# A change to a kernel

A Trainium2 kernel in raw Bass. Each change is traced through the code before it is run; then its result is given, and at the end why.

## The inputs

From the reference program:

~~~python
D_MODEL = 1024
BATCH = 1
SEQ = 512
DEPTH = 2
GRID_W = 64
CTX_LEN = 256
N_MIXERS = 2
GLA_HEADS = 4
GLA_DK = D_MODEL // 2
GLA_DV = D_MODEL
GLA_DK_HEAD = GLA_DK // GLA_HEADS
GLA_DV_HEAD = GLA_DV // GLA_HEADS
GLA_LOW_RANK = 16
GLA_GATE_NORM = 16.0
GLA_CHUNK = 64
ROPE_BASE = 10000.0
NA_HEADS = 16
NA_HEAD_DIM = D_MODEL // NA_HEADS
NA_KH = 8
NA_KW = 16
D_FF = 2816
CONV_W = 3
EPS = 1e-6
MLA_HEADS = 8
QK_NOPE_DIM = 64
QK_ROPE_DIM = 32
QK_HEAD_DIM = QK_NOPE_DIM + QK_ROPE_DIM
V_HEAD_DIM = 64
Q_LORA_RANK = 384
KV_LORA_RANK = 256
ROPE_THETA = 10000.0
Q_BLOCK = 128
RWKV_HEAD_DIM = 64
RWKV_HEADS = 4
RWKV_WIDTH = RWKV_HEADS * RWKV_HEAD_DIM
DECAY_LORA = 64
AAA_LORA = 64
GATE_LORA = 128
MV_LORA = 32
GN_EPS = 64e-5
CONV_WIDTH = 256
CONV_K = 3
D_FF_2 = 4 * D_MODEL
N_BRANCH = 3
NORM_EPS = 1e-6
GATE_COLS = N_BRANCH * D_MODEL
MLA_COLS = Q_LORA_RANK + KV_LORA_RANK + QK_ROPE_DIM
RWKV_COLS = 3 * RWKV_WIDTH + DECAY_LORA + AAA_LORA + GATE_LORA
def setup_inputs(seed=0):
    out = dict(first_inputs(seed))
    for name, value in second_inputs(seed + 1).items():
        if name != "x":
            out[name + "_2"] = value
    return out
def setup_inputs(seed=0):
    import zlib
    import numpy as np
    out = dict(_drawn_inputs(seed))
    spreads = {}
    factors = {'norm1_g': 4.235,
     'norm2_g': 4.04,
     'ffn_conv_b': 6.329,
     'gla_a_b': 3.822,
     'gla_norm_g': 7.955,
     'na_rpb': 8.0,
     'mla_q_a_norm_2': 8.0,
     'mla_kv_a_norm_2': 6.423,
     'mla_q_norm_2': 8.0,
     'mla_k_norm_2': 8.0,
     'rwkv_w2_2': 5.763,
     'rwkv_a0_2': 4.202,
     'rwkv_k_k_2': 2.858,
     'rwkv_k_a_2': 2.706,
     'rwkv_ln_w_2': 3.156,
     'rwkv_ln_b_2': 8.0,
     'rwkv_v_mu_2': 3.514,
     'rwkv_v0_2': 7.405}
    for name, (base, spread) in spreads.items():
        noise = np.random.default_rng([zlib.crc32(name.encode()), seed]).standard_normal(out[name].shape)
        drawn = base * np.exp(spread * noise) if base else spread * noise
        out[name] = __import__('jax').numpy.asarray(drawn.astype(out[name].dtype))
    for name, factor in factors.items():
        out[name] = (out[name] * factor).astype(out[name].dtype)
    return out
~~~

## The kernel

This version passes the check below. Parts that the changes do not touch are left out, as marked.

~~~python
import numpy as np
import concourse.bass as bass
import concourse.mybir as mybir
F32 = mybir.dt.float32
I32 = mybir.dt.int32
FR = mybir.dt.float32r
ALU = mybir.AluOpType
ACT = mybir.ActivationFunctionType
AX = mybir.AxisListType
D = 1024
TL, TC = 512, 256
TA = TL + TC
# ... lines 13 to 27 left out
    at, out = 0, {}
# ... lines 29 to 36 left out
    at, out = 0, {}
# ... lines 38 to 51 left out
    def at(self, *key):
        if not key or key[0] is None:
            return None, 0
        if not self.sem:
            return None, 0
        return self.sem[key[0]], self.count[key]
# ... lines 58 to 63 left out
    def then_inc(self, sem, by):
        return self
class Port:
# ... lines 67 to 69 left out
    def up(self, name, *key):
        by = 16 if self.name == "sp" else 1
        assert self.ev.maker.setdefault(name, self.name) == self.name, name
        n = self.n[name] = self.n.get(name, 0) + by
        if key or name not in self.ev.count:
            if self.ev.sem:
                assert n <= self.ev.count[(name,) + key], (name, key)
            else:
                self.ev.count[(name,) + key] = n
        if self.name != "sp":
            self.own = (name, n)
        return self.ev.sem.get(name), by
    def wait_ge(self, sem, n):
        if sem is None or n <= self.seen.get(sem.name, 0):
            return
        self.seen[sem.name] = n
        if self.eng is not None:
            self.eng.wait_ge(sem, n)
# ... lines 88 to 102 left out
    def f(self, o, i, func, bias=0.0, scale=1.0, total=None):
        self.behind()
        return self.eng.activation(o, i, func, bias=bias, scale=scale, accum_out=total) if self.eng else Nothing()
# ... lines 106 to 119 left out
    def cp(self, o, i):
        self.behind()
        return self.eng.tensor_copy(o, i) if self.eng else Nothing()
# ... lines 123 to 145 left out
    for _ in gen:
# ... lines 147 to 150 left out
    def take(self, *key):
        b = self.ids[self.i % len(self.ids)]
        self.i += 1
        self.ev.bank[key] = (b, self.size)
        before = []
        for j in range(b, b + self.size):
            if self.freed.get(j) not in before:
                before.append(self.freed.get(j))
            self.freed[j] = key
        return self.PS[:, 512 * b:512 * (b + self.size)], [x for x in before if x]
def program(nc, T, out, ctx):
    ev = Events()
    at = ev.at
# ... lines 164 to 206 left out
    LAT, CTX, LOW = (TC, TL), (0, TC), (0, TL)
# ... lines 208 to 210 left out
        o, _ = VS[name]
# ... lines 212 to 221 left out
    def banks(ids, size=1):
        return Banks(ev, PS, ids, size, turn["freed"])
    def psum(*key):
        b, size = ev.bank.get(key, (0, 1))
        return PS[:, 512 * b:512 * (b + size)]
# ... lines 227 to 229 left out
        before = turn["used"].get(i)
# ... lines 231 to 255 left out
    class Split:
# ... lines 257 to 267 left out
        def act(self, act, upto):
            for j in range(self.made["act"], min(upto, len(self.specs))):
# ... lines 270 to 273 left out
                act.f(self.view(j, 0), raw((self.name, j), nk * cw), ACT.Copy).then_inc(*act.up("w_hi", self.name, j))
# ... lines 275 to 303 left out
    def emptied(pe, before):
        for x in before:
            pe.wait_ge(*at(*x))
    def square_act(act, st, n, s, seg, z):
        t0, tn = seg
        if n == 0:
            act.f(acc[:, t0:t0 + tn], X[:, n, t0:t0 + tn], ACT.Square, scale=1 / 32).then_inc(*act.up("sq", st, n, s))
        else:
            act.f(sqt[z][:, 0:tn], X[:, n, t0:t0 + tn], ACT.Square, scale=1 / 32).then_inc(*act.up("sq", st, n, s))
    def square_add(e, name, st, n, s, seg, z):
        t0, tn = seg
# ... lines 315 to 327 left out
        for s, (t0, tn) in enumerate(segs):
# ... lines 329 to 334 left out
        for s, (t0, tn) in enumerate(segs):
# ... lines 336 to 355 left out
    def norm_dve(dve, st, segs, gain, shift, lo):
        late, z = [], 0
        def low():
# ... lines 359 to 363 left out
            if shift is not None:
                dve.stt(lo_, y, shift(k, s), hi_.bitcast(F32), ALU.add, ALU.subtract).then_inc(*dve.up("nl", st, k, s))
            else:
                dve.tt(lo_, y, hi_.bitcast(F32), ALU.subtract).then_inc(*dve.up("nl", st, k, s))
# ... lines 368 to 379 left out
    def norm_act(act, st, segs, shift, hi):
        z = 0
        for k in range(8):
            for s, (t0, tn) in enumerate(segs):
# ... lines 384 to 389 left out
                else:
                    act.f(o, y, ACT.Copy).then_inc(*act.up("nh", st, k, s))
# ... lines 392 to 423 left out
    def ada_act(act, i, g0, g1):
        for g in range(g0, g1):
# ... lines 426 to 431 left out
            act.f(arow_[:, :], psum("ada_row", i, g), ACT.Copy).then_inc(*act.up("ada_row", i, g))
# ... lines 433 to 458 left out
    QK = [ga(2 * TA).rearrange("p (w t) -> p w t", w=2) for _ in range(2)]
# ... lines 460 to 471 left out
    S = [[ga(256), ga(256)], [ga(256), ga(256)]]
# ... lines 473 to 505 left out
        for _ in levels(0):
# ... lines 507 to 551 left out
    def gla_sp(sp):
# ... lines 553 to 558 left out
        def project(h):
            stream(sp, ("g_qk", h), ("gla_in_full", "g_full", h, 1, 1), [(W, 0, 8, h * 128, 128), (W, 0, 8, 512 + h * 128, 128)])
            stream(sp, ("g_v", h), ("gla_in_full", "gv_full", h, 5), [(W, 0, 8, 1024 + h * 256, 256)])
# ... lines 562 to 571 left out
    def gla_pe(pe):
        rg = banks(range(8))
# ... lines 574 to 578 left out
        for s, (t0, tn) in enumerate(LC):
# ... lines 580 to 585 left out
        cur = {"rg": rg}
        def project(h):
            wq, wk = slot(("g_qk", h), (8, 128), (8, 128))
            pe.wait_ge(*loaded("g_qk", h))
            for q, wt in enumerate((wq, wk)):
                for s, (t0, tn) in enumerate((CTX, LAT)):
                    o, before = cur["rg"].take("gla_made", "g_in", h, q, s)
                    emptied(pe, before)
                    for k in range(8):
                        t = pe.mm(o[:, 0:tn], wt[:, k, :], H[:, k, t0:t0 + tn], k == 0, k == 7)
                        if k == 7:
                            t.then_inc(*pe.up("gla_in_full", "g_full", h, q, s))
                        if k % 4 == 3:
                            yield
                    yield
                o, before = cur["rg"].take("roped", "rope_u", h, q)
                emptied(pe, before)
                pe.wait_ge(*at("gla_made", "g_in", h, q, 1))
                pe.wait_ge(*at("ld_perm_g"))
                pe.mm(o, permg, QK[h % 2][:, q, TC:TA], True, True).then_inc(*pe.up("gla_in_full", "rope_full", h, q))
                yield
                yield
                yield
            wv, = slot(("g_v", h), (8, 256))
            pe.wait_ge(*loaded("g_v", h))
            for c in range(6):
                o, before = cur["rg"].take("gla_made", "g_v", h, c)
                emptied(pe, before)
                for k in range(8):
                    t = pe.mm(o[:, 0:256], H[:, k, c * 128:c * 128 + 128], wv[:, k, :], k == 0, k == 7)
                t.then_inc(*pe.up("gla_in_full", "gv_full", h, c))
                yield
                yield
# ... lines 619 to 772 left out
        for part, _ in enumerate(gla_run(levels, chunks, inputs, project, gates, ready, back, finish, lambda i, a, b: ada_pe(pe, cur["rg"], i, a, b))):
            cur["rg"] = (banks([6, 7]), banks(range(8)))[part]
        pe.end("gla")
    def gla_act(act):
# ... lines 777 to 790 left out
        def project(h):
            z = h % 2
            for q, scl in enumerate((128 ** -0.5, 1.0)):
                for s, (t0, tn) in enumerate((CTX, LAT)):
                    yield
                    yield
                    act.wait_ge(*at("gla_in_full", "g_full", h, q, s))
                    if h >= 2:
                        act.wait_ge(*at("o_full", h - 2, 0, 5))
                    act.f(QK[z][:, q, t0:t0 + tn], psum("gla_made", "g_in", h, q, s)[:, 0:tn], ACT.Copy,
                          scale=scl).then_inc(*act.up("gla_made", "g_in", h, q, s))
                    yield
                yield
                yield
                yield
            for c in range(6):
                yield
                act.wait_ge(*at("gla_in_full", "gv_full", h, c))
                act.f(VB[z][:, c, :], psum("gla_made", "g_v", h, c)[:, 0:256], ACT.Copy).then_inc(*act.up("gla_made", "g_v", h, c))
                yield
# ... lines 811 to 818 left out
        def gates(h):
# ... lines 820 to 823 left out
            act.f(z2, z2, ACT.Exp, scale=-1.0).then_inc(*act.up("decay_exp", "l0"))
            act.f(z2, z2, ACT.Ln, bias=1.0).then_inc(*act.up("decay_exp", "l0", h))
            z = h % 2
            for d in (1, 0):
# ... lines 828 to 835 left out
                act.f(qe(h, d), B2[z][:, d, :], ACT.Exp, scale=sgn).then_inc(*act.up("decay_exp", "qe", h, d))
                act.f(EL[z][:, d, :], B2[z][:, d, :].rearrange("p (c s) -> p c s", s=CH)[:, :, lst], ACT.Exp,
                      scale=sgn).then_inc(*act.up("decay_exp", "el", h, d))
                act.f(kd(h, d), kd(h, d), ACT.Exp, scale=-sgn).then_inc(*act.up("decay_exp", "kde", h, d))
# ... lines 840 to 844 left out
        def back(h):
            for n, c in enumerate(back_order):
                yield
                if n < 5:
# ... lines 849 to 851 left out
                    act.f(KT[1][n % 2], psum("kt", h, 1, n)[:, 0:128], ACT.Copy).then_inc(*act.up("kt", h, 1, n))
                yield
                if n:
                    cs = slice(c * CH, c * CH + CH)
                    act.wait_ge(*at("o_full", h, 1, n))
                    act.f(O[:, 2 * h:2 * h + 2, cs], psum("o_b", h, n)[:, 0:256].rearrange("p (e t) -> p e t", e=2),
                          ACT.Copy).then_inc(*act.up("o_b", h, n))
                yield
        def levels(k):
            for l in range(LEV + 2):
                if l < LEV:
# ... lines 863 to 865 left out
                    act.f(D_[:, :, 0:hs], D_[:, :, 0:hs], ACT.Exp, scale=-1 / 16).then_inc(*act.up("ex"))
                    act.f(D_[:, :, hs:], D_[:, :, hs:], ACT.Exp, scale=1 / 16).then_inc(*act.up("ex", k, l))
                yield
        def chunks(k):
            h, seg = g_items[k]
            def key(x):
                c = 2 * seg + x
                if c < 5:
# ... lines 874 to 877 left out
                    act.f(KT[0][i % 2], psum("kt", h, 0, c)[:, 0:128], ACT.Copy).then_inc(*act.up("kt", h, 0, c))
# ... lines 879 to 886 left out
        def finish(h):
            for e_ in range(2):
# ... lines 889 to 892 left out
                act.f(hq[e_], O[:, 2 * h + e_, :], ACT.Square, scale=1 / 16).then_inc(*act.up("gla_gated", "fn_sq", h, e_))
            for n, (j, s) in enumerate(f_parts):
# ... lines 895 to 902 left out
                act.f(rtmp[:, 0:tn], psum("gla_normed", "gu", h, j, s)[:, 0:tn], ACT.Tanh, scale=0.5).then_inc(
# ... lines 904 to 913 left out
    def gla_dve(dve):
# ... lines 915 to 925 left out
        for s, (t0, tn) in enumerate(LC):
            dve.wait_ge(*at("decay_full", "t1_full", s))
            dve.cp(T1[0:32, t0:t0 + tn], psum("t1", s)[0:32, 0:tn]).then_inc(*dve.up("t1", s))
        def project(h):
            for q in range(2):
                x = QK[h % 2][:, q, TC:TA]
                for _ in range(6):
                    yield
                yield
                dve.wait_ge(*at("gla_in_full", "rope_full", h, q))
                dve.wait_ge(*at("ld_sin_g"))
                dve.tt(rtmp, psum("roped", "rope_u", h, q), sing, ALU.mult).then_inc(*dve.up("roped", "rope_u", h, q))
                yield
                dve.wait_ge(*at("rope_c", h, q))
                dve.tt(x, x, rtmp, ALU.add).then_inc(*dve.up("roped", "rope", h, q))
                yield
            for c in range(12):
                yield
# ... lines 944 to 980 left out
        def back(h):
            for n, c in enumerate(back_order):
                yield
                yield
                if n < 5:
                    o = psum("st", h, 1, n)[:, 0:256]
                    dve.wait_ge(*at("st_full", h, 1, n))
                    if n == 0:
                        if h:
                            dve.wait_ge(*at("o_full", h - 1, 1, 5))
                        dve.cp(S[1][1], o).then_inc(*dve.up("st", h, 1, n))
# ... lines 992 to 997 left out
        def levels(k):
            h, seg = g_items[k]
            z = h % 2
            b2, qk = B2[z], QK[z]
            for l in range(LEV + 2):
# ... lines 1003 to 1012 left out
                if 1 <= l <= LEV:
# ... lines 1014 to 1019 left out
                    dve.tt(v(KQ[m % 4]), v(qk[:, :, 256 * seg:256 * seg + 256]),
                           Dl[j % 2].rearrange("p (d n s) -> p d n s", d=2, s=2 * hs)[:, :, :, hs:], ALU.mult).then_inc(*dve.up("kq_v", k, j))
                yield
        def chunks(k):
# ... lines 1024 to 1036 left out
            def outputs(x):
# ... lines 1038 to 1041 left out
                if c == 1:
                    dve.cp(ov, src).then_inc(*dve.up("o_f", k, x))
# ... lines 1044 to 1046 left out
                if c < 5:
                    o = psum("st", h, 0, c)[:, 0:256]
                    dve.wait_ge(*at("st_full", h, 0, c))
                    if c == 0:
                        dve.cp(S[0][1], o).then_inc(*dve.up("st", h, 0, c))
# ... lines 1052 to 1092 left out
        run(gla_run(levels, chunks, inputs, project, gates, ready, back, finish, lambda i, a, b: ada_dve(dve, i, a, b)))
        dve.end("gla")
    def gla_pool(pool):
        for n in range(1, 8):
            square_add(pool, "ss_p", "g", n, 1, CTX, 1)
        def project(h):
            for q in range(2):
                x = QK[h % 2][:, q, TC:TA]
                for _ in range(7):
                    yield
                pool.wait_ge(*at("gla_in_full", "rope_full", h, q))
                pool.wait_ge(*at("ld_cos_g"))
                pool.tt(x, x, cosg, ALU.mult).then_inc(*pool.up("rope_c", h, q))
                yield
                yield
            for c in range(12):
                yield
# ... lines 1110 to 1129 left out
        def levels(k):
            h, seg = g_items[k]
            qk = QK[h % 2]
            for l in range(LEV + 2):
                if l < LEV:
# ... lines 1135 to 1140 left out
                    kq_ = bass.AP(qk.tensor, qk.offset + TA + 256 * seg, [list(qk.ap[0]), [-TA, 2], [2 * hs, 128 // hs], [1, hs]])
# ... lines 1142 to 1153 left out
        run(gla_run(levels, chunks, inputs, project, gates, ready, back, finish, ada))
# ... lines 1155 to 1169 left out
        for what, f0, n, nk in ffn_groups(i):
# ... lines 1171 to 1199 left out
        if what in ("out", "down"):
# ... lines 1201 to 1208 left out
    def ffn_pe(pe, i):
        st, segs, rg, split = f"f{i}", ffn_segs(i), banks(range(8)), ffn_split(i)
        for j, (what, f0, n, nk) in enumerate(ffn_groups(i)):
# ... lines 1212 to 1214 left out
            src, ready = {"out": (lambda k, t0, tn: mix_at(i, k, t0, tn), lambda k, s: ("mix_lo", i, k, s)),
                          "down": (Gs, lambda k, s: ("g_lo", st, f0 + k, s))}.get(
                              what, (Hs, lambda k, s: ("nl", st, k, s)))
# ... lines 1218 to 1222 left out
    def ffn_act(act, i):
        st, segs, split = f"f{i}", ffn_segs(i), ffn_split(i)
        act.after("gla" if i == 0 else "na")
        split.act(act, 1)
        for k in range(8):
            for s, (t0, tn) in enumerate(segs):
                act.f(mix_at(i, k, t0, tn)[0], o_at(i, k, t0, tn), ACT.Copy).then_inc(*act.up("mix_hi", i, k, s))
        def squares(j, what, f0, n, st2):
            for t in range(2):
                for s, seg in enumerate(segs):
                    act.wait_ge(*at("x", st, what, f0, n + t, s))
                    k, z = n + t, x_squares(i, n + t, s)
                    if st2 == "fin":
# ... lines 1236 to 1238 left out
                        act.f(c, X[:, k, seg[0]:seg[0] + seg[1]], ACT.Square, scale=V("final_g", k)).then_inc(*act.up("sqg", k))
# ... lines 1240 to 1247 left out
        for j, (what, f0, n, nk) in enumerate(ffn_groups(i)):
# ... lines 1249 to 1254 left out
            for t in range(2):
                for s, (t0, tn) in enumerate(segs):
                    f = f0 + n + t
                    c = fac[f % 2][:, t0:t0 + tn]
                    if what == "gate":
# ... lines 1260 to 1262 left out
                        act.f(c, psum(*freed_by(i, j, what, f0, n)(t, s))[:, 0:tn], ACT.Identity, bias=V(f"conv_b{i}", f),
                              scale=V(f"conv_w{i}_1", f)).then_inc(*act.up("cc", st, f, s))
                        act.wait_ge(*at("cv", st, f, s))
                        act.f(c, c, ACT.Silu).then_inc(*act.up("gs", st, f, s))
                    elif what == "value":
# ... lines 1268 to 1270 left out
                        act.f(Gs(n + t, t0, tn)[0], c, ACT.Copy).then_inc(*act.up("g_hi", st, f, s))
            if what == "out":
                squares(j, what, f0, n, st)
            elif what == "down" and f0 == 16:
                squares(j, what, f0, n, "na" if i == 0 else "fin")
# ... lines 1276 to 1282 left out
    def ffn_dve(dve, i):
        st, segs, split = f"f{i}", ffn_segs(i), ffn_split(i)
        dve.after("gla" if i == 0 else "na")
# ... lines 1286 to 1291 left out
        for j, (what, f0, n, nk) in enumerate(ffn_groups(i)):
# ... lines 1293 to 1321 left out
    def ffn_pool(pool, i):
        st, segs = f"f{i}", ffn_segs(i)
        for st2 in (st, "na" if i == 0 else "fin"):
# ... lines 1325 to 1334 left out
    QT, KTt = [naa(TL) for _ in range(2)], [naa(TA) for _ in range(2)]
    VX = [naa(9 * 128).rearrange("p (c e) -> p c e", c=9) for _ in range(2)]
    Pm = [naa(1024).rearrange("p (h t) -> p h t", h=2) for _ in range(2)]
    PT = [naa(1024).rearrange("p (h c t) -> p h c t", h=2, c=4) for _ in range(2)]
# ... lines 1339 to 1343 left out
    NQK = (("q", 0, LAT), ("k", 1, LAT), ("k", 2, CTX))
# ... lines 1345 to 1349 left out
    def na_turns(project, spread, scores, flip, values):
        run(project(0))
        scores(0)
        for it, (tl, m) in enumerate(na_work):
            if m == 0:
                bg = project(tl + 1) if tl < 7 else iter(())
# ... lines 1356 to 1359 left out
            next(bg, None)
            flip(it)
            next(bg, None)
            next(bg, None)
            values(it)
    def idle(*a):
        pass
    def na_sp(sp):
        W = T["na_w_qkv"][0]
        todo = [(p, tl) for tl in range(8) for p in ("qk", "v")]
        def fetch():
            if todo:
                p, tl = todo.pop(0)
                stream(sp, ("na" + p, tl), ("na_lo", p, tl), [(W, 0, 8, tl * 128, 128), (W, 0, 8, 1024 + tl * 128, 128)]
                       if p == "qk" else [(W, 0, 8, 2048 + tl * 128, 128)])
        for _ in range(4):
# ... lines 1376 to 1386 stand in the diff
                sp.after("f0")
            else:
                sp.wait_ge(*at("na_max", "n_mx", it - 3, 1))
            sp.dma(nbias[it % 3], T["na_bias"][it]).then_inc(*sp.up(f"ld_bias{it % 3}", it))
        na_turns(project, idle, scores, idle, idle)
    def na_pe(pe):
# ... lines 1393 to 1408 stand in the diff
                emptied(pe, before)
                for k in range(8):
                    pe.wait_ge(*at("nl", "na", k, int(t0 == 0)))
                    t = three(o[:, 0:tn], wh, wl, slice(t0, t0 + tn), k)
                    if k == 7:
                        t.then_inc(*pe.up("na_in_full", "n_full", tl, j))
# ... lines 1415 to 1432 stand in the diff
                pe.wait_ge(*at("na_made", "n_vt", tl, 1))
                for c in range(3):
                    v = V_AT[3 * g + c]
                    t = pe.tr(o[:, c * 128:c * 128 + 128], VT[:, v:v + 128], ident)
                t.then_inc(*pe.up("na_in_full", "nvx_full", tl, g))
                yield
                yield
        def scores(it):
# ... lines 1441 to 1448 stand in the diff
                for hf in range(2):
                    rows = slice(64 * hf, 64 * hf + 64)
                    t = pe.mm(o[:, 512 * hf + c:512 * hf + c + 256], QT[u][rows, m * 128:m * 128 + 128], KTt[u][rows, k0:k0 + 256], True, True)
# ... lines 1452 to 1461 stand in the diff
        def values(it):
            tl, m = na_work[it]
            if m == 0:
                _, before = o_ring.take("na_out", tl, 3)
                emptied(pe, before)
            o = PS[:, 512 * 6 + 128 * m:512 * 6 + 128 * m + 128]
            pe.wait_ge(*at("n_pt", it, 1))
            pe.wait_ge(*at("na_made", "n_vx", tl, 2))
            for j, c in enumerate(NV_OF[m]):
                for hf in range(2):
                    t = pe.mm(o[64 * hf:64 * hf + 64, :], VX[tl % 2][:, c, 64 * hf:64 * hf + 64], PT[it % 2][:, hf, j, :], j == 0, j == 3)
            t.then_inc(*pe.up("no_full", it))
        na_turns(project, idle, scores, flip, values)
        pe.end("na")
    def na_act(act):
        act.after("f0")
        def split_act(p, tl):
            o, n = (0, 2048) if p == "qk" else (4096, 1024)
            act.wait_ge(*loaded("na" + p, tl))
            if tl:
                act.wait_ge(*(at("na_in_full", "n_full", tl - 1, 2) if p == "qk" else at("na_in_full", "nv_full", tl - 1, 1)))
            act.f(NF[2][:, o:o + n], raw(("na" + p, tl), n), ACT.Copy).then_inc(*act.up("na_hi", p, tl))
# ... lines 1484 to 1502 stand in the diff
                if tl:
# ... lines 1504 to 1509 stand in the diff
                if tl >= 2:
                    act.wait_ge(*at("no_full", 4 * (tl - 2) + 3))
                act.f(VX[u][:, 3 * g:3 * g + 3, :], psum("na_made", "n_vx", tl, g)[:, 0:384].rearrange("p (c e) -> p c e", c=3),
                      ACT.Copy).then_inc(*act.up("na_made", "n_vx", tl, g))
# ... lines 1514 to 1520 stand in the diff
            for hf in range(2):
                act.f(Pm[z][:, hf, :], o[:, 512 * hf:512 * hf + 512], ACT.Exp, bias=nst[z][:, 2 + hf:3 + hf],
                      total=nst[z][:, 4 + hf:5 + hf]).then_inc(*(act.up("n_ex", it) if hf else act.up("n_ex")))
        na_turns(project, idle, scores, idle, idle)
        act.end("na")
    def na_dve(dve):
        dve.after("f0")
        rstd_dve(dve, "na", LC)
# ... lines 1529 to 1535 stand in the diff
                s = o[:, 512 * hf:512 * hf + 512]
                dve.ttr(s, s, nbias[it % 3][:, 512 * hf:512 * hf + 512], ALU.add, NEG, ALU.max, nst[z][:, hf:hf + 1]).then_inc(*dve.up("na_max", "n_mx", it, hf))
            dve.ts(nst[z][:, 2:4], nst[z][:, 0:2], -1.0, None, ALU.mult, None).then_inc(*dve.up("na_max", "n_mx", it, 2))
        def spread(it):
            z = it % 2
            dve.wait_ge(*at("n_ex", it))
            dve.recip(nst[z][:, 4:6], nst[z][:, 4:6]).then_inc(*dve.up("n_dg"))
            if it >= 2:
                dve.wait_ge(*at("nt_full", it - 2, 1))
            dve.tt(dg[z], bc(ident, 1, 2), bc(nst[z][:, 4:6], 2, 128), ALU.mult).then_inc(*dve.up("n_dg", it))
        def flip(it):
            for hf in range(2):
# ... lines 1548 to 1554 stand in the diff
            o = PS[:, 512 * 6 + 128 * m:512 * 6 + 128 * m + 128].rearrange("p (c r) -> p r c", r=8)
            dve.cp(by_rows(NO[:, tl, :])[:, :, 16 * m:16 * m + 16], o).then_inc(*dve.up("na_out", tl, m))
        na_turns(lambda tl: iter(()), spread, scores, flip, values)
        dve.end("na")
    def na_parts(k, t0, tn):
        return [by_cols(z[:, k, t0:t0 + tn]) if t0 else z[:, k, t0:t0 + tn] for z in (nhh, nhl)]
    def na_pool(pool):
        pool.after("f0")
        def split_pool(p, tl):
            o, n = (0, 2048) if p == "qk" else (4096, 1024)
            hi, lo = NF[2][:, o:o + n], NF[2][:, o + n:o + 2 * n]
            pool.wait_ge(*at("na_hi", p, tl))
            pool.tt(lo, raw(("na" + p, tl), n), hi.bitcast(F32), ALU.subtract).then_inc(*pool.up("na_lo", p, tl))
# ... lines 1568 to 1578 stand in the diff
    r_sum, q_sum = acc[:, TC:TA], rstd[:, TC:TA]
    def final_pe(pe):
        rg = banks(range(4, 8))
        for j, (x, name) in enumerate(((r_sum, ("ss_p", "fin", 7, 0)), (q_sum, ("ssg", 7)))):
            o, before = rg.take("final", "fin_v", j)
            emptied(pe, before)
            pe.wait_ge(*at(*name))
            sums_pe(pe, o, x, 4).then_inc(*pe.up("fin_full", j))
        for j, x in enumerate((r_sum, q_sum)):
            o, before = rg.take(*(("fin_x", 7), ("nx", "h0", 7, 0))[j])
            emptied(pe, before)
            pe.wait_ge(*at("final", "fin_d", j))
            pe.mm(o, ones, x, True, True).then_inc(*pe.up("fin_full", j, "row"))
    def final_dve(dve):
        r, q = rs8[:, 0:4], rs8[:, 4:8]
        dve.wait_ge(*at("fin_full", 0))
# ... lines 1595 to 1605 left out
        for k in range(9):
# ... lines 1607 to 1610 left out
            if k:
                hi, lo = h2_at(k - 1)
                dve.wait_ge(*at("nh", "h0", k - 1, 0))
                dve.tt(lo, like(sqt[(k - 1) % 2], lo), like(hi.bitcast(F32), lo), ALU.subtract).then_inc(*dve.up("nl", "h0", k - 1, 0))
# ... lines 1615 to 1622 left out
    def h2_made(l, k):
        return at("nl", ("h0", "a1")[l], k, 0)
# ... lines 1625 to 1627 left out
    def halve_act(act, n, *key):
        o = ev.slot.get(key, 0) * SLOT + 1024
        act.wait_ge(*loaded(*key))
        act.f(ringr[:, o:o + n], raw(key, n), ACT.Copy).then_inc(*act.up("t_hi", *key))
# ... lines 1632 to 1671 left out
    sa.at = a_at
# ... lines 1673 to 1698 left out
        for it, (p, m) in enumerate(m_work):
# ... lines 1700 to 1791 left out
    def mla_pe(pe, l):
        rg = banks(range(8))
# ... lines 1794 to 1820 left out
        t_ring, p_ring, side_ring = banks(range(6)), banks((0, 2, 4), 2), banks([6, 7])
        cur = {"side": side_ring}
        def front():
            yield 10
            for c in range(5):
                o, before = t_ring.take("mla_made", "ct", l, c)
# ... lines 1827 to 1854 left out
            cur["side"] = banks([4, 5, 7])
        s_ring, o_ring = banks([0, 2], 2), banks([6])
        def pair(p):
            for w in range(2):
                for hd in range(2):
                    o, before = cur["side"].take("mla_head", "qk", l, p, w, hd)
# ... lines 1861 to 1866 left out
        def scores(it):
            p, m = m_work[it]
            n = 128 * (m + 1)
            o, before = s_ring.take("m_pt", l, it)
            emptied(pe, before)
            pe.wait_ge(*at("mla_head", "qk", l, p, 1, 1))
# ... lines 1873 to 1884 left out
        def values(it):
            p, m = m_work[it]
            if m == 0:
                _, before = o_ring.take("m_oa", l, p, 3)
# ... lines 1889 to 1896 left out
        class Side:
            def take(self, *key):
                return cur["side"].take(*key)
        def side():
            for j in range(6):
                o, before = cur["side"].take("cv_c", l, j)
# ... lines 1903 to 1910 left out
            yield from merge_pe(pe, Side(), l, 2, 2, YC, ("conv", "yc", l, 1))
# ... lines 1912 to 1919 left out
    def m_in_act(act, l, j):
        act.wait_ge(*loaded("m_in", l, j))
        act.wait_ge(*(at(*last_up(0)) if l else at("pr_full", "f1", j_value(1), 1, 0)))
        act.f(m_hi_at(l, j), raw(("m_in", l, j), 672 * M_CUT[j][1]), ACT.Copy).then_inc(*act.up("t_hi", "m_in", l, j))
# ... lines 1924 to 1928 left out
    def mla_act(act, l):
# ... lines 1930 to 1937 left out
        def front():
# ... lines 1939 to 1943 left out
            for t in M_ORDER:
                act.wait_ge(*at("mla_in", "mi", l, t, 1))
                act.f(jq[:, 0:384], M1q[:, t, :], ACT.Square, scale=384 ** -0.5, total=ss8[:, t:t + 1]).then_inc(*act.up("mla_made", "m_sq"))
                act.f(jq[:, 384:640], M1k[:, t, 0:256], ACT.Square, scale=1 / 16, total=ss8[:, 4 + t:5 + t]).then_inc(*act.up("mla_made", "m_sq"))
                act.f(jq[:, 640:672], M1k[:, t, 256:288], ACT.Square, scale=96 ** -0.5, total=pe4[:, t:t + 1]).then_inc(*act.up("mla_made", "m_sq", l, t))
# ... lines 1949 to 1951 left out
            for c in range(5):
                act.wait_ge(*at("mla_in_full", "ct_full", l, c))
                act.f(cT[c], psum("mla_made", "ct", l, c), ACT.Identity, scale=V(f"q_a_norm{l}", c) if c < 3 else V(f"kv_a_norm{l}", c - 3)).then_inc(
                    *act.up("mla_made", "ct", l, c))
            yield 5
            for t in range(4):
# ... lines 1958 to 1960 left out
                act.f(jq.rearrange("p (b x) -> p b x", b=2), half_heads(psum("mla_in", "qn", l, t)), ACT.Square, scale=96 ** -0.5).then_inc(
# ... lines 1962 to 1964 left out
                act.f(jk[:, 0:512].rearrange("p (h e) -> p h e", h=8), kv[:, :, 0, :], ACT.Square, scale=96 ** -0.5).then_inc(*act.up("mla_made", "k_sq", l, t))
                act.f(MV[:, t, :, :], kv[:, :, 1, :], ACT.Copy).then_inc(*act.up("mla_made", "mv", l, t))
# ... lines 1967 to 1969 left out
        def pair(p):
            for w in range(2):
                for hd in range(2):
# ... lines 1973 to 1975 left out
                    act.f(QKH[p % 2][w][0:96, hd, :], psum("mla_head", "qk", l, p, w, hd)[0:96, :], ACT.Identity,
                          scale=V(f"{'qk'[w]}_norm{l}")[0:96, :]).then_inc(*act.up("mla_head", "qk", l, p, w, hd))
# ... lines 1978 to 1988 left out
        def side():
            for j in range(6):
# ... lines 1991 to 1995 left out
                act.f(CC[j], psum("cv_c", l, j), ACT.Copy).then_inc(*act.up("cv_c", l, j))
# ... lines 1997 to 2002 left out
    def rope_tables(dve):
        a, k, r = rt_[0], rt_[1], rt_[2]
        dve.wait_ge(*at("ld_pos", 1))
        dve.cp(rt_[3][:, 0:4], pos4.bitcast(I32)).then_inc(*dve.up("rt"))
# ... lines 2007 to 2033 left out
    def mla_dve(dve, l):
# ... lines 2035 to 2037 left out
        def front():
            rope_gains(dve, l)
            for t in M_ORDER:
                dve.wait_ge(*at("mla_in_full", "mi_full", l, t))
                dve.cp(M1q[:, t, :], psum("mla_in", "mi", l, t, 0)[:, 0:384]).then_inc(*dve.up("mla_in", "mi", l, t, 0))
                dve.cp(M1k[:, t, :], psum("mla_in", "mi", l, t, 1)[:, 0:288]).then_inc(*dve.up("mla_in", "mi", l, t, 1))
# ... lines 2044 to 2098 left out
        def flip(it):
# ... lines 2100 to 2103 left out
            dve.cp(MPT[it % 2][:, :, 0:n], psum("m_pt", l, it).rearrange("p (h t) -> p h t", h=2)[:, :, 0:n]).then_inc(*dve.up("m_pt", l, it))
        def values(it):
            p, m = m_work[it]
            dve.wait_ge(*at("mo_att", l, it))
            dve.cp(OA[:, p, 128 * m:128 * m + 128], PS[:, 512 * 6 + 128 * m:512 * 6 + 128 * m + 128]).then_inc(*dve.up("m_oa", l, p, m))
# ... lines 2109 to 2149 left out
    ra.at = s_base + 8 * TL
# ... lines 2151 to 2202 left out
        o_, _ = CS["cmf"]
# ... lines 2204 to 2216 left out
        rg = banks(range(8))
# ... lines 2218 to 2401 left out
        rg = turn["rg8"] = banks(range(8))
# ... lines 2403 to 2412 left out
    def rw_act(act, l):
        halve_act(act, 1024, "rw", l, 0)
        act.after(f"m{l}")
        for n in range(8):
# ... lines 2417 to 2419 left out
            act.f(C[:, n, 1:513], psum("rw_made", "r_c", l, n), ACT.Copy).then_inc(*act.up("rw_made", "r_c", l, n))
        if l:
            halve_act(act, 256, "rv1")
            act.wait_ge(*at("rw_in_full", "xv_full"))
            act.f(xv[0:32, 1:513], psum("rw_made", "xv")[0:32, :], ACT.Copy).then_inc(*act.up("rw_made", "xv"))
        halve_act(act, 1024, "mg", l, 0, 0)
        def chain():
# ... lines 2427 to 2430 left out
            for n in range(2):
                for j in range(3):
# ... lines 2433 to 2436 left out
                    else:
                        act.f(g_[:, n, :], o, ACT.Copy).then_inc(*act.up("rw_made", "wag", l, n, j))
# ... lines 2439 to 2453 left out
            for n in range(2):
# ... lines 2455 to 2457 left out
                act.f(EC[:, n, :, 1:129], d4, ACT.Exp, scale=-KAP).then_inc(*act.up("rw_made", "ec"))
                act.f(EC[:, n, :, 0], lastc, ACT.Exp, scale=KAP / 2).then_inc(*act.up("rw_made", "ec"))
                act.f(EN[:, n, :], Dm[:, n, :], ACT.Exp, scale=KAP).then_inc(*act.up("rw_made", "ec"))
                act.f(wm[:, n, :], lastc, ACT.Exp, scale=-KAP / 2).then_inc(*act.up("rw_made", "ec", l, n))
            yield
            yield
            for j, dst in enumerate((vt, bt, ktk)):
                for n in range(2):
                    act.wait_ge(*at("rw_in_full", "tr_full", l, j, n))
                    act.f(dst[:, :, n * 128:n * 128 + 128], psum("rw_made", "tr_in", l, j, n).rearrange("p (c f) -> p c f", c=4),
                          ACT.Copy).then_inc(*act.up("rw_made", "tr_in", l, j, n))
            yield
        def loop(n):
            hp = slice(2 * n, 2 * n + 2)
            for c in range(4):
                for _ in range(5):
                    yield
                for step in range(4):
                    yield
                    if step < 3:
# ... lines 2478 to 2483 left out
                        act.f(N[:, hp, :], h2_(psum("rw_copied", "N_a", l, n, c, step)), ACT.Copy).then_inc(*act.up("rw_copied", "N_a", l, n, c, step))
# ... lines 2485 to 2487 left out
                act.f(Xm[:, hp, :], h2_(psum("rw_copied", "X0", l, n, c)), ACT.Copy).then_inc(*act.up("rw_copied", "X0", l, n, c))
                yield
                for lv in range(1, 4):
                    yield
                    if lv < 3:
                        act.wait_ge(*at("rw_inverse_full", "Wt_full", l, n, c, lv))
                        act.f(Wt[:, hp, :], h2_(psum("rw_copied", "Wt", l, n, c, lv)), ACT.Copy).then_inc(*act.up("rw_copied", "Wt", l, n, c, lv))
# ... lines 2495 to 2499 left out
                act.f(U[:, n * 128:n * 128 + 128], psum("rw_copied", "U", l, n, c)[:, 0:128], ACT.Copy).then_inc(*act.up("rw_copied", "U", l, n, c))
# ... lines 2501 to 2504 left out
                act.f(yT[:, n, cs], psum("rw_copied", "yT", l, n, c)[:, 0:128], ACT.Copy).then_inc(*act.up("rw_copied", "yT", l, n, c))
                yield
        rw_turns(chain(), loop, merge_act(act, l, 0))
        for n in range(2):
            act.wait_ge(*at("rw_normed", "ym", l, n))
            act.f(rtm[n], yT[:, n, :], ACT.Square, scale=1 / 8).then_inc(*act.up("rw_made", "y_sq", l, n))
    def rw_dve(dve, l):
# ... lines 2512 to 2517 left out
        def chain():
# ... lines 2519 to 2521 left out
            if l == 0:
                dve.cp(vfirst[:, :].rearrange("p (k t) -> p k t", k=2), rv).then_inc(*dve.up("rw_in", "vf"))
# ... lines 2524 to 2569 left out
        def loop(n):
            hp, hds = slice(2 * n, 2 * n + 2), (2 * n, 2 * n + 1)
            dve.wait_ge(*at("rw_made", "tr_in", l, 2, 1))
            for c in range(4):
# ... lines 2574 to 2588 left out
                for step in range(4):
                    yield
                    if step < 2:
# ... lines 2592 to 2594 left out
                        dve.cp(Nt[:, hp, :], h2_(psum("rw_power", "Nt_v", l, n, c, step))).then_inc(*dve.up("rw_power", "Nt_v", l, n, c, step))
# ... lines 2596 to 2600 left out
                for hd in hds:
                    dve.wait_ge(*at("rw_inverse_full", "Rs_full", l, c, hd))
                    dve.cp(Rs[:, hd * 64:hd * 64 + 64], psum("rw_inverse", "Rs", l, c, hd)[:, 0:64]).then_inc(*dve.up("rw_inverse", "Rs", l, c, hd))
                yield
                for lv in range(1, 4):
                    yield
                    dve.wait_ge(*at("rw_inverse_full", "Wb_full", l, n, c, lv))
                    dve.cp(Wb[:, hp, :], h2_(psum("rw_inverse", "Wb", l, n, c, lv))).then_inc(*dve.up("rw_inverse", "Wb", l, n, c, lv))
# ... lines 2609 to 2659 left out
        for what, q, n in q_groups():
# ... lines 2661 to 2680 left out
        rg, split = turn["rg8"], q_split(l)
        for j, (what, q, n) in enumerate(q_groups()):
# ... lines 2683 to 2703 left out
    def tail_act(act, l):
# ... lines 2705 to 2709 left out
        for j, (what, q, n) in enumerate(q_groups()):
# ... lines 2711 to 2716 left out
            for t in range(2):
# ... lines 2718 to 2720 left out
                if what == "gate":
# ... lines 2722 to 2725 left out
                    act.f(mh[:, k, :], MG[k], ACT.Copy).then_inc(*act.up("merge_made", "q_mh", l, k))
# ... lines 2727 to 2755 left out
        for j, (what, q, n) in enumerate(q_groups()):
# ... lines 2757 to 2860 left out
        turn.update(freed={}, slot=0, used={})
# ... lines 2862 to 3001 left out
~~~

## The check

Each version is built for the chip and then run in the instruction-level simulator with its race detector on. The run must end, and the outputs must be finite and agree with the reference within bounds. A version can fail by a data race, a semaphore race, a deadlock, NaN or inf, wrong values, a read of memory that it has not written, or a refusal by the build. The simulator fills memory that was never written with NaN and refuses most reads of bytes that still belong to an earlier tile.

## Change 1, to the kernel above

~~~diff
--- before.py
+++ after.py
@@ -1376,11 +1376,11 @@
             fetch()
         def project(tl):
             fetch()
-            for _ in range(6):
+            for _ in range(10):
                 yield
             if tl < 7:
                 fetch()
-            for _ in range(10):
+            for _ in range(6):
                 yield
         def scores(it):
             if it < 3:
@@ -1393,16 +1393,15 @@
         rg = banks(range(8))
         rstd_pe(pe, rg, "na", LC, ("ss_p", "ss_p"))
         rows_pe(pe, rg, "na", LC)
-        s_ring, t_ring, o_ring = banks([0, 2], 2), banks([4, 5]), banks([6])
+        s_ring, o_ring = banks([0, 2], 2), banks([6])
         cur = {"rg": rg}
         w8 = lambda o, n: NF[2][:, o:o + n].rearrange("p (k c) -> p k c", k=8)
         def three(o, wh, wl, c, k):
             pe.mm(o, wh[:, k, :], nhh[:, k, c], k == 0, False)
             pe.mm(o, wh[:, k, :], nhl[:, k, c], False, False)
             return pe.mm(o, wl[:, k, :], nhh[:, k, c], False, k == 7)
-        def project(tl):
-            pe.wait_ge(*at("na_lo", "qk", tl))
-            for what, j, (t0, tn) in NQK:
+        def qk(tl, parts):
+            for what, j, (t0, tn) in parts:
                 o_ = 0 if what == "q" else 1024
                 wh, wl = w8(o_, 1024), w8(2048 + o_, 1024)
                 o, before = cur["rg"].take("na_made", "n_in", tl, j)
@@ -1415,18 +1414,23 @@
                     if k == 3:
                         yield
                 yield
+        def project(tl):
+            pe.wait_ge(*at("na_lo", "qk", tl))
+            yield from qk(tl, NQK[:2])
             wh, wl = w8(4096, 1024), w8(5120, 1024)
             pe.wait_ge(*at("na_lo", "v", tl))
             for s, (t0, tn) in enumerate(LC):
                 o, before = cur["rg"].take("na_made", "n_vt", tl, s)
                 emptied(pe, before)
                 for k in range(8):
+                    pe.wait_ge(*at("nl", "na", k, s))
                     t = three(o[:, 0:tn], wh, wl, slice(t0, t0 + tn), k)
                     if k == 7:
                         t.then_inc(*pe.up("na_in_full", "nv_full", tl, s))
                     if k == 3:
                         yield
                 yield
+            yield from qk(tl, NQK[2:])
             for g in range(3):
                 o, before = cur["rg"].take("na_made", "n_vx", tl, g)
                 emptied(pe, before)
@@ -1441,8 +1445,8 @@
             tl, m = na_work[it]
             u = tl % 2
             if it == 0:
-                cur["rg"] = banks([7])
-            o, before = s_ring.take("n_ex", it)
+                cur["rg"] = banks([4, 5, 7])
+            o, before = s_ring.take("n_pt", it, 1)
             emptied(pe, before)
             pe.wait_ge(*at("na_made", "n_in", tl, 2))
             for c, k0 in ((0, TC + NKEY[m]), (256, 0)):
@@ -1452,10 +1456,9 @@
             t.then_inc(*pe.up("ns_full", it))
         def flip(it):
             z = it % 2
+            pe.wait_ge(*at("n_dg", it))
             for hf in range(2):
-                o, before = t_ring.take("n_pt", it, hf)
-                emptied(pe, before)
-                pe.wait_ge(*at("n_dg", it))
+                o = psum("n_pt", it, 1)[:, 512 * hf:512 * hf + 512]
                 for c in range(4):
                     t = pe.mm(o[:, c * 128:c * 128 + 128], Pm[z][:, hf, c * 128:c * 128 + 128], dg[z][:, hf, :], True, True)
                 t.then_inc(*pe.up("nt_full", it, hf))
@@ -1484,19 +1487,19 @@
         rstd_act(act, "na", LC)
         split_act("qk", 0)
         norm_act(act, "na", LC, ada_gain(1, 0, f_col)[1], na_parts)
+        def qk(tl, what, j, t0, tn):
+            yield
+            act.wait_ge(*at("na_in_full", "n_full", tl, j))
+            if tl >= 2:
+                act.wait_ge(*at("ns_full", 4 * (tl - 2) + 3))
+            act.f(QT[tl % 2] if what == "q" else KTt[tl % 2][:, t0:t0 + tn], psum("na_made", "n_in", tl, j)[:, 0:tn], ACT.Copy,
+                  scale=64 ** -0.5 if what == "q" else 1.0).then_inc(*act.up("na_made", "n_in", tl, j))
+            yield
         def project(tl):
             u = tl % 2
             split_act("v", tl)
-            for what, j, (t0, tn) in NQK:
-                yield
-                dst = QT[u] if what == "q" else KTt[u][:, t0:t0 + tn]
-                act.wait_ge(*at("na_in_full", "n_full", tl, j))
-                if tl >= 2:
-                    act.wait_ge(*at("ns_full", 4 * (tl - 2) + 3))
-                act.f(dst, psum("na_made", "n_in", tl, j)[:, 0:tn], ACT.Copy, scale=64 ** -0.5 if what == "q" else 1.0).then_inc(*act.up("na_made", "n_in", tl, j))
-                yield
-            if tl < 7:
-                split_act("qk", tl + 1)
+            for what, j, (t0, tn) in NQK[:2]:
+                yield from qk(tl, what, j, t0, tn)
             for s, (t0, tn) in enumerate(LC):
                 yield
                 act.wait_ge(*at("na_in_full", "nv_full", tl, s))
@@ -1504,6 +1507,10 @@
                     act.wait_ge(*at("na_in_full", "nvx_full", tl - 1, 2))
                 act.f(VT[:, t0:t0 + tn], psum("na_made", "n_vt", tl, s)[:, 0:tn], ACT.Copy).then_inc(*act.up("na_made", "n_vt", tl, s))
                 yield
+            what, j, (t0, tn) = NQK[2]
+            yield from qk(tl, what, j, t0, tn)
+            if tl < 7:
+                split_act("qk", tl + 1)
             for g in range(3):
                 yield
                 act.wait_ge(*at("na_in_full", "nvx_full", tl, g))
@@ -1514,7 +1521,7 @@
                 yield
         def scores(it):
             z = it % 2
-            o = psum("n_ex", it)
+            o = psum("n_pt", it, 1)
             act.wait_ge(*at("na_max", "n_mx", it, 2))
             if it >= 2:
                 act.wait_ge(*at("nt_full", it - 2, 1))
@@ -1529,7 +1536,7 @@
         norm_dve(dve, "na", LC, *ada_gain(1, 0, f_col), na_parts)
         def scores(it):
             z = it % 2
-            o = psum("n_ex", it)
+            o = psum("n_pt", it, 1)
             dve.wait_ge(*at("ns_full", it))
             dve.wait_ge(*at(f"ld_bias{it % 3}", it))
             for hf in range(2):
@@ -1548,7 +1555,7 @@
                 dve.wait_ge(*at("nt_full", it, hf))
                 if it >= 2:
                     dve.wait_ge(*at("no_full", it - 2))
-                dve.cp(PT[it % 2][:, hf, :, :], psum("n_pt", it, hf).rearrange("p (c t) -> p c t", c=4)).then_inc(*dve.up("n_pt", it, hf))
+                dve.cp(PT[it % 2][:, hf, :, :], psum("n_pt", it, 1)[:, 512 * hf:512 * hf + 512].rearrange("p (c t) -> p c t", c=4)).then_inc(*dve.up("n_pt", it, hf))
         def values(it):
             tl, m = na_work[it]
             dve.wait_ge(*at("no_full", it))
@@ -1568,11 +1575,11 @@
         split_pool("qk", 0)
         def project(tl):
             split_pool("v", tl)
-            for _ in range(6):
+            for _ in range(10):
                 yield
             if tl < 7:
                 split_pool("qk", tl + 1)
-            for _ in range(10):
+            for _ in range(6):
                 yield
         na_turns(project, idle, idle, idle, idle)
         pool.end("na")
~~~

### Trace

1. Hunks in order.
 - `na_sp.project`: the second `fetch()` moves from after 6 yields to after 10; ring slots of `naqk`/`nav`.
 - `na_pe`: `t_ring` on banks 4, 5 goes. `qk(tl, parts)` is split out. Order becomes q, k(LAT), v(LAT), v(CTX), k(CTX), vx. A wait on `nl` is added to the v loop.
 - `na_pe.scores`: side ring `[7]` becomes `[4, 5, 7]`; the score pair is taken under `("n_pt", it, 1)`.
 - `na_pe.flip`: no take; it writes the score banks of `it` after `n_dg`.
 - `na_act`: same reorder; `split_act("qk", tl+1)` moves after k(CTX); `scores` reads the renamed bank.
 - `na_dve`: `scores` and `flip` use the renamed bank.
 - `na_pool.project`: 6/10 becomes 10/6.

2. Who registers `("n_pt", it, 1)`? `s_ring.take("n_pt", it, 1)` sets `ev.bank[key] = (b, 2)`, so `psum("n_pt", it, 1)` is 1024 columns: banks 0-1 for even `it`, 2-3 for odd. The slices `512 * hf` give one bank per half. The release key is counted by DVE's `up("n_pt", it, hf)` with hf = 1, made after the copy of hf = 0. No printed line looks up a bank as `("n_ex", it)` or `("n_pt", it, 0)` any longer; the `n_ex` event itself is still raised and awaited by `spread`.

3. Can `flip(0)` overwrite scores that ACT still reads? ACT's Exp for hf = 0 and 1 reads banks 0 and 1; the second raises `up("n_ex", it)`. ScalarE's queue is strict FIFO, and the count includes both increments. DVE `spread(0)` has `dve.wait_ge(*at("n_ex", it))`, then the reciprocal, then `dg` with `up("n_dg", it)`. PE has `pe.wait_ge(*at("n_dg", it))` before its first write. DVE's in-place `ttr` finished before ACT began, by `na_max` key 2. The chain covers both banks.

4. Can `scores(2)` overwrite a flipped tile? Its take returns banks 0-1 with `before = [("n_pt", 0, 1)]`, and `emptied` waits for DVE's second copy. For it = 17 the pair is banks 2-3, released by `("n_pt", 15, 1)`; for it = 31 likewise by `("n_pt", 29, 1)`. The two halves of DVE's copies are in separate banks, so PE writing hf = 1 while DVE copies hf = 0 is no same-bank access; the Trainium skill's PSUM page makes collision a matter of bank and quadrant.

5. Accumulation bits: each flip matmul is start and stop in one, at 128 disjoint columns. A later `first_mm` clears only bits, and nothing adds afterwards. The next score matmuls are also single groups. Stale bits do no harm. Row tiles: scores use hf = 0 into the lower bank and hf = 1 into the upper, as the slices `512 * hf + c` show. Flip's full-row matmuls on those banks are separated from both neighbouring score uses by the semaphore chains of steps 3 and 4.

6. Does the sharing make a cycle? The prologue runs `scores(0)` only, and the ring has two pairs. Lines 1356 to 1359 are left out; the score call for the next `it` presumably sits there, before `flip(it)`. With one score ahead, `scores(it+1)` needs `n_pt` of it-1, produced by DVE `flip(it-1)` in the previous trip. That needs `nt_full(it-1)` from PE's previous trip and `no_full(it-3)`. `flip(it)` needs `n_dg(it)`, which needs Exp(it) and `nt_full(it-2, 1)`. All point backwards. No cycle under that depth, which the three-deep bias buffers do not contradict.

7. Side ring `[4, 5, 7]`: does it meet another user? `s_ring` holds 0-3 and `o_ring` 6; `values` writes bank 6 only. `t_ring` was the only other user of 4 and 5. The first takes inherit `freed` from `project(0)` and wait there. Each later side take waits for ACT's `na_made` copy three tiles back, already earlier in ACT's order. The later phases take through the same `freed` dictionary, so they wait on `n_pt`, `na_made` and `na_out`.

8. Generator steps. PE: q 2, k 2, v 4, k 2, vx 3 × 2 = 16. ACT gives the same 16. SP and Pool: 10 + 6 = 16. After ten yields PE and ACT have both finished k(CTX), and ACT's `split_act("qk", tl+1)`, SP's fetch and Pool's split all sit there. The total is unchanged, and with k(CTX) done at step 10 the scheduling against `scores` of the next `tl` likely holds.

9. Weights in NF[2]: q and k occupy 0-4095, v 4096-6143. Could `split_act("qk", 1)` overwrite weights in use? It waits for `na_in_full, n_full, 0, 2`, now raised after v, which still follows all q and k matmuls. `split_act("v", 1)` waits `nv_full, 0, 1`, the last v read. Pool's low half follows `na_hi`. Counts on `na_in_full` and `na_made` follow the new program order on their single makers, PE and ACT, so thresholds and increments move together.

10. First v tile, tl = 0: CTX columns of `nhh`/`nhl` are now read by v(CTX) before k(CTX) has waited. The added `pe.wait_ge(*at("nl", "na", k, s))` runs over `LC`. Is s = 1 CTX? The k loop uses `int(t0 == 0)`, which is 1 for CTX at t0 = 0, and norm code counts s over the same `LC`. LAT was awaited by q. Covered for all k from 0 to 7.

11. VT, KTt, VX: ACT's VT write keeps the wait on `nvx_full, tl-1, 2`; QT and KTt keep `ns_full, 4*(tl-2)+3`; transposes wait `n_vt, tl, 1`. `scores` waits `n_in, tl, 2`, which in ACT's FIFO follows q and k(LAT) too.

12. SP: four fetches load qk0, v0, qk1, v1. `project(0)` adds qk2, then v2 at step 10. With a three-slot ring v2 needs `na_lo qk1`, issued by Pool at step 10 of `project(0)`, and qk3 in `project(1)` needs `na_lo v1`. For tl = 6, qk in `project(4)` needs `na_lo v4`. The slot count is left out, but the delayed fetch only waits on earlier splits, and bias loads behind it gain no forward dependency.

13. Forecast: no fault is found. The riskiest new access is flip's write over the score banks, closed by `pe.wait_ge(*at("n_dg", it))` after `n_ex`, with reuse closed by `emptied` on `("n_pt", it-2, 1)`. The residual doubt lies in lines 1356 to 1359. The version is expected to pass.

Verdict before the run: it passes the check (chance of passing: 92 in 100).

### Result

The version passed the check.

## Why change 1 passed

A near version failed with a data race:

~~~text
RaceCondition: Single-core race (core 0)
READ(na_l_61) without proper synchronization with prior op WRITE(na_l_61) which is DVE instruction #900, but this READ is only synchronized with DVE instructions through #899.
[cut]
~~~

From that version to this one:

~~~diff
--- before.py
+++ after.py
@@ -1377,9 +1377,9 @@
         def project(tl):
             fetch()
-            for _ in range(6):
+            for _ in range(10):
                 yield
             if tl < 7:
                 fetch()
-            for _ in range(10):
+            for _ in range(6):
                 yield
         def scores(it):
@@ -1424,4 +1424,5 @@
                 emptied(pe, before)
                 for k in range(8):
+                    pe.wait_ge(*at("nl", "na", k, s))
                     t = three(o[:, 0:tn], wh, wl, slice(t0, t0 + tn), k)
                     if k == 7:
~~~

In the old `project`, the whole `NQK` loop ran before the v loop. Its line `pe.wait_ge(*at("nl", "na", k, int(t0 == 0)))` waited for the CTX columns of `nhh` and `nhl` during k(CTX). The v loop needed no wait of its own.

The change places v(CTX) ahead of `yield from qk(tl, NQK[2:])`, so v(CTX) becomes the first reader of those columns. The q and k(LAT) tiles wait only with index 0. The added `pe.wait_ge(*at("nl", "na", k, s))` supplies the missing wait: s = 1 is CTX, for k from 0 to 7.

The near version lacks that line. Its message reports a read of `na_l_61` ordered only through DVE #899, while the write is DVE #900. The tensor is likely the low part `nhl`, the reader a PE matmul in v(CTX), and #900 the last CTX `nl` write; the message names none of these. The other differing hunk only moves a yield count in `na_sp.project` and orders no reader of `nhl`.

The deciding rule comes from the code and the message: a reader moved ahead of the wait that covered it against another engine's write needs a wait covering that write itself, unless a wait passed before it on its engine already covers the producer's write. The score-bank sharing holds separately, through `pe.wait_ge(*at("n_dg", it))` and `emptied` on the `n_pt` key.

On a chip. No chip run of this version is shown, and a pass in the simulator leaves that open.

The trace in hindsight. The forecast was right. Step 10 decided it: it found that v(CTX) now precedes k(CTX) and that the added wait covers s = 1 for eight values of k. The recount agrees on 16 yields, ten of them through k(CTX), on columns 0-4095 and 4096-6143 of `NF[2]`, and on the pair at banks 2-3 for it = 17 and 31.

Step 6 guessed the score call in the left-out part of `na_turns`. Step 12 assumed a three-slot ring, and step 7 relied on later phases that are not printed. The pass settles for the simulator that no deadlock or race arises there. Step 13 called the flip write the riskiest access, while the near run shows the v(CTX) read failing.

To carry over. When tiles are reordered on one engine, find the first reader of each input in the new order and check that a wait covering the producer stands at it or before it, not only at a tile now issued later.
